# A change to a kernel

A Trainium2 kernel in Tile. Each change is traced through the code before it is run; then its result is given, and at the end why.

## The inputs

From the reference program:

~~~python
D_MODEL = 1024
BATCH = 1
SEQ = 1024
DEPTH = 1
CHUNK = 64
P_DIM = 256
SB_HEAD_DIM = 64
SB_WIDTH = 3 * D_MODEL // 8
SB_HEADS = SB_WIDTH // SB_HEAD_DIM
SB_QBLOCK = 128
ML_HEADS = 4
ML_WIDTH = 3 * D_MODEL // 8
ML_HEAD_DIM = ML_WIDTH // ML_HEADS
CONV_K = 4
SGU_WIDTH = D_MODEL - SB_WIDTH - ML_WIDTH
SGU_GROUPS = 4
SGU_GROUP_DIM = SGU_WIDTH // SGU_GROUPS
SGU_BLOCK = 128
IN_SPLITS = (SB_WIDTH, SB_WIDTH, SB_WIDTH, ML_WIDTH, ML_WIDTH, ML_WIDTH, ML_WIDTH, ML_HEADS, ML_HEADS, SGU_WIDTH, SGU_WIDTH)
N_IN = 3 * SB_WIDTH + 4 * ML_WIDTH + 2 * ML_HEADS + 2 * SGU_WIDTH
N_GROUPS = 4
EXPERTS_PER_GROUP = 8
N_EXPERTS = N_GROUPS * EXPERTS_PER_GROUP
TOP_K = 2
D_EXPERT = D_MODEL // 4
MOE_BLOCK = 512
EPS = 1e-6
kernel_name = "hymba_style_sb_mlstm_gmlp_hmoe_ple"
F32 = jnp.float32
~~~

The reference program's inputs, by name, type and shape:

~~~text
x: float32 [1, 1024, 1024]
p: float32 [1, 1, 1024, 256]
norm1_g: float32 [1, 1024]
w_in: float32 [1, 1024, 3208]
conv_w: float32 [1, 4, 768]
conv_b: float32 [1, 768]
igate_b: float32 [1, 4]
fgate_b: float32 [1, 4]
mnorm_g: float32 [1, 384]
sb_out_g: float32 [1, 384]
sgu_ln_g: float32 [1, 256]
sgu_ln_b: float32 [1, 256]
sgu_w: float32 [1, 4, 128, 128]
sgu_b: float32 [1, 4, 128]
sgu_out_g: float32 [1, 256]
w_out: float32 [1, 1024, 1024]
norm2_g: float32 [1, 1024]
router_gw: float32 [1, 1024, 4]
router_gb: float32 [1, 4]
router_ew: float32 [1, 1024, 32]
router_eb: float32 [1, 32]
w_gate: float32 [1, 32, 1024, 256]
w_up: float32 [1, 32, 1024, 256]
w_down: float32 [1, 32, 256, 1024]
ple_norm_g: float32 [1, 1024]
ple_gate_w: float32 [1, 1024, 1024]
ple_proj_w: float32 [1, 256, 1024]
final_g: float32 [1024]
~~~

## The kernel

This version passes the check below. Parts that the changes do not touch are left out, as marked.

~~~python
import math
from contextlib import ExitStack
import concourse.bass as bass
import concourse.tile as tile
from concourse import mybir
from concourse.bass import ds
from concourse.masks import make_identity
from concourse._compat import with_exitstack
F32 = mybir.dt.float32
F16 = mybir.dt.float16
I32 = mybir.dt.int32
AF = mybir.ActivationFunctionType
OP = mybir.AluOpType
AX = mybir.AxisListType
PSUM = bass.MemoryType.PSUM
DRAM = bass.MemoryType.DRAM
P = 128
S = 1024
D = 1024
NT = S // P
KT = D // P
EPS = 1e-6
SW = 64.0
ISW = 1.0 / SW
HA = 6
DA = 64
WA = HA * DA
HM = 4
DM = 96
WM = HM * DM
WU = 256
NG = 4
CQA, CKA, CVA = 0, 384, 768
CQB, CKB, CVB, COB = 1152, 1536, 1920, 2304
CUC = 2696
NE = 32
EPG = 8
DE = 256
CAP = 128
BIG = 1 << 20
NB = WM + 8
NWS2 = 5
NWS3 = 4
EARLY = 6
NX = 3
NH = 3
WAKE = 40
SHIFT = ()
MMP = ("mid", "mm")
AFTERW = 1
HS = 16.0
RMS = (2, "mid")
NORM = (2, "late")
EMB = (2, "mid")
TURN = (0, "up")
PPD = "emb"
OUT = "up"
# ... lines 58 to 69 stand in the diff
def add(k, *ops): _p[k] += ops
for t, (L, C) in enumerate(TILES):
    add((L, "turned"), ("load", t))
    add((L + RMS[0], RMS[1]), ("rms", t))
    add((L + NORM[0], NORM[1]), ("norm", t))
    add((L + EMB[0], EMB[1]), ("embed", t))
    add((C + TURN[0], TURN[1]), ("turned", t))
    for i in range(2):
        add((C + i, MMP[i]), ("mm", t, i))
        add((C + i, PPD), ("emb", t, i))
        add((C + i, "gate"), ("gate", t, i), ("square", t, i), ("gained", t, 512 * i, 512 * i + 512))
    add((C + 2, OUT), ("out", t))
# ... lines 82 to 88 stand in the diff
def hybrid_kernel(ctx, tc, x, p, norm1_g, w_in, conv_w, conv_b, igate_b, fgate_b, mnorm_g, sb_out_g,
                  sgu_ln_g, sgu_ln_b, sgu_w, sgu_b, sgu_out_g, w_out, norm2_g,
                  router_gw, router_gb, router_ew, router_eb, w_gate, w_up, w_down,
                  ple_norm_g, ple_gate_w, ple_proj_w, final_g, out, dbg=None, stop=99):
    nc = tc.nc
    dbg = dbg or {}
    def pool(c, name, bufs=1, side="left", space=None):
        kw = {"space": space} if space is not None else {"side": side, "reuse_waits": "tile"}
        return c.enter_context(tc.tile_pool(name=name, bufs=bufs, **kw))
    const = pool(ctx, "const")
    dram = pool(ctx, "dram", space=DRAM)
    ps = pool(ctx, "ps", 1, space=PSUM)
    small = pool(ctx, "small", 4)
    jk = const.tile([P, D], F16, name="jk")
    turn = {}
    def bank(which, name, dt=F32, n=512):
        i = turn.get(which, 0)
        turn[which] = i + 1
        b = which[i % len(which)]
        return ps.tile([P, n], dt, tag="b" + b, name=name)
    def tap(name, view, src):
        if name in dbg:
            nc.sync.dma_start(view(dbg[name]), src)
    def rows(src, n):
        return bass.AP(tensor=src.tensor, offset=src.offset, ap=[[0, P], [1, n]])
    def rsq(ms, n, cnt, name, tag):
        a = small.tile([P, n], F32, name=name + "a", tag=tag + "a")
        nc.vector.tensor_scalar(a, ms, 1.0 / cnt, EPS, op0=OP.mult, op1=OP.add)
        r = small.tile([P, n], F32, name=name + "r", tag=tag + "r")
        nc.gpsimd.tensor_tensor(r, a, nhalf[:, :n], op=OP.pow)
        return r
    def rnorm(src, n, name, tag):
        ms = small.tile([P, 1], F32, name=name, tag=tag + "m")
        nc.scalar.activation(jk[:, :n], src, AF.Square, accum_out=ms)
        return rsq(ms, 1, n, name, tag)
    def split(hi, lo, src, scale):
        nc.scalar.activation(hi, src, AF.Copy, scale=scale)
        nc.vector.scalar_tensor_tensor(lo, src, scale, hi, op0=OP.mult, op1=OP.subtract)
    def mm3(o, a, w, first, last):
        nc.tensor.matmul(o, a[0], w[0], start=first, stop=False)
        nc.tensor.matmul(o, a[0], w[1], start=False, stop=False)
        nc.tensor.matmul(o, a[1], w[0], start=False, stop=last)
    nc.scalar.preload_act_table_set("sigmoid_and_others")
    nhalf = const.tile([P, 8], F32, name="nhalf")
    nc.vector.memset(nhalf, -0.5)
    ident = const.tile([P, P], F32, name="ident")
    make_identity(nc, ident)
    identh = const.tile([P, P], F16, name="identh")
    nc.vector.tensor_copy(identh, ident)
    negm = const.tile([P, P], F16, name="negm")
    nc.vector.memset(negm, 0.0)
    nc.gpsimd.affine_select(negm, negm, pattern=[[-1, P]], compare_op=OP.is_gt, fill=-60000.0,
                            base=0, channel_multiplier=1)
    wc = const.tile([P, 2 * P], F32, name="wc")
    COLS = wc[:, P:].rearrange("p (n t h) -> p n t h", n=4, h=HM)
    wmask = wc[:, :P]
    nc.vector.memset(wmask, 0.0)
    nc.gpsimd.affine_select(wmask, wmask, pattern=[[1, P]], compare_op=OP.is_ge, fill=-1e30,
                            base=0, channel_multiplier=-1)
    tri = const.tile([P, P], F16, name="tri")
    nc.vector.memset(tri, 1.0)
    nc.gpsimd.affine_select(tri, tri, pattern=[[1, P]], compare_op=OP.is_gt, fill=0.0,
                            base=0, channel_multiplier=-1)
    ones = const.tile([P, P], F16, name="ones")
    nc.vector.memset(ones, 1.0)
    one1 = const.tile([P, 1], F32, name="one1")
    nc.vector.memset(one1, 1.0)
    gv = const.tile([P, 2, 64], F32, name="gv")
    gates = gv[:, 0].rearrange("p (q t h) -> p q t h", q=2, h=HM)
    vec = gv[:, 1]
    zqk = dram.tile([2 * WM, S], F32, name="zqk")
    zvb = dram.tile([S, HM * (DM + 1)], F32, name="zvb")
    zob = dram.tile([S, WM], F32, name="zob")
    zyc = dram.tile([S, WU], F32, name="zyc")
    mxd = dram.tile([NT * HM, P], F32, name="mxd")
    dcd = dram.tile([NT * HM, 1], F32, name="dcd")
    hn2s = dram.tile([S, 2 * D], F16, name="hn2s")
    h2s = dram.tile([S, D], F32, name="h2s")
    perm = dram.tile([S, 4], I32, name="perm")
    tab = dram.tile([S * NE, 4], I32, name="tab")
# ... lines 169 to 252 left out
    at = pool(cA, "at", 2, "right")
# ... lines 254 to 286 left out
    with ExitStack() as cx:
# ... lines 288 to 292 left out
        def load(t):
# ... lines 294 to 299 left out
        def turned(t):
# ... lines 301 to 328 left out
        load(0)
        nc.scalar.dma_start(g1, rows(norm1_g, D))
        with tc.manual_schedule(engines=FOUR):
            awake(48)
            WV = load_w("wv", [(CVA, WA)], "wst4")
            load(1)
            root(0)
            norm(0)
            turned(0)
            for _ in split_w(WV):
                pass
            load(2)
# ... lines 341 to 344 left out
            for t in range(NT):
# ... lines 346 to 348 left out
                if t + 1 < NT:
                    turned(t + 1)
# ... lines 351 to 353 left out
                if t + 3 < NT:
                    load(t + 3)
# ... lines 356 to 429 left out
        live = []
# ... lines 431 to 520 left out
        be = mi[:, HM + R:2 * R + HM]
# ... lines 522 to 551 left out
        live = [fetch(0), fetch(1)]
# ... lines 553 to 557 left out
    class Step:
# ... lines 559 to 588 left out
        def turned(self):
# ... lines 590 to 629 left out
    class Rows:
        def __init__(self, c):
            self.c, self.sl, self.early, self.po = c, slice(c * P, c * P + P), c < 2, {}
        def tile(self, shape, tag, bufs=1):
# ... lines 634 to 737 left out
        def turned(self):
# ... lines 739 to 867 left out
        def slots(self, which="4"):
# ... lines 869 to 936 left out
    with tc.manual_schedule(engines=FOUR):
# ... lines 938 to 946 left out
        for s in range(NSLOT + 2):
# ... lines 948 to 985 left out
            stage(s - 3, "turned")
# ... lines 987 to 1047 left out
    class Expert:
# ... lines 1049 to 1052 left out
        def fetch(self, slot, a, q=nc.sync):
# ... lines 1054 to 1084 left out
        def turned(self):
# ... lines 1086 to 1121 left out
        def scatter(self):
            return nc.gpsimd.indirect_dma_start(
                out=h2s, out_offset=bass.IndirectOffsetOnAxis(ap=self.tb[:, 1:2], axis=0),
                in_=self.yo, in_offset=None, bounds_check=S - 1, oob_is_err=False, compute_op=OP.add)
        def run(self):
# ... lines 1127 to 1133 left out
            self.turned()
# ... lines 1135 to 1150 left out
            self.scatter()
# ... lines 1152 to 1156 left out
        def fetch(self, slot, a, q=nc.sync):
# ... lines 1158 to 1170 left out
    for e in range(NE):
# ... lines 1172 to 1175 left out
        parts += [(NE, a) for a in GW.get(e, ())]
# ... lines 1177 to 1283 left out
    with tc.manual_schedule(engines=FOUR):
        T[0].turned()
        T[2].decay()
        T[2].load_y()
        for s in range(2, NT + 1):
            at_(s, "scores")
            at_(s - 1, "turned")
# ... lines 1291 to 1398 left out
    with tc.If(over > CAP):
        with tc.tile_pool(name="ovc", bufs=1, side="right") as ovc:
            xo = ovc.tile([P, 2, KT, P], F16, name="xTo")
            late = ovc.tile([1, 1], F32, name="late")
            nc.vector.tensor_reduce(late, cnt[:, 1], axis=AX.X, op=OP.max)
            lateh = ovc.tile([1, 1], F16, name="lateh")
            nc.vector.tensor_scalar(lateh, late, 0.0, 2.0 * S, op0=OP.is_gt, op1=OP.mult)
            least = ovc.tile([1, S // CAP], I32, name="least")
            nc.gpsimd.iota(least, pattern=[[CAP, S // CAP]], base=0, channel_multiplier=0)
            nc.vector.tensor_scalar(least[:, 0:1], late, 0.0, float(S), op0=OP.is_le, op1=OP.mult)
# ... lines 1409 to 1421 left out
            pl = bank("4", "late")[:, :1]
# ... lines 1423 to 1429 left out
    def refill(e):
        while retired[0] < KEEP(e) and ready:
# ... lines 1432 to 1454 left out
        R.at = R.s[:, D + NT * NE:D + NT * NE + NT]
        nc.vector.tensor_reduce(R.at, w, axis=AX.X, op=OP.add)
# ... lines 1457 to 1483 left out
    class Gate:
# ... lines 1485 to 1491 left out
        def load(self, s=0, n=None):
# ... lines 1493 to 1501 left out
        def rms(self):
            ms = small.tile([P, 1], F32, name=f"ms{self.t}", tag="ms")
            nc.scalar.activation(jk, self.h3, AF.Square, accum_out=ms)
            self.r = rsq(ms, 1, D, f"rg{self.t}", "n3")
        def norm(self):
            nc.vector.tensor_scalar(self.hn, self.h3, self.r, None, op0=OP.mult)
        def embed(self, which="7"):
            pt = bank(which, f"ptr{self.t}")[:, :2 * P]
            for k in range(2):
                nc.tensor.transpose(pt[:, k * P:(k + 1) * P], self.pin[:, k * P:(k + 1) * P], ident)
            split(self.pT[:, 0], self.pT[:, 1], pt.rearrange("p (k t) -> p k t", k=2), 1.0)
        def turned(self, which="74"):
            for k0 in range(0, KT, 4):
                pt = bank(which[k0 // 4], f"h3t{self.t}{k0}")
                for k in range(4):
                    nc.tensor.transpose(pt[:, k * P:(k + 1) * P], self.hn[:, (k0 + k) * P:(k0 + k + 1) * P], ident)
                split(self.hT[:, 0, k0:k0 + 4], self.hT[:, 1, k0:k0 + 4], pt.rearrange("p (k t) -> p k t", t=P), HS)
        def mm(self, nh, which="7", cuts=(0, 512)):
            for a, b in zip(cuts, cuts[1:]):
                pg = bank(which, f"pgt{self.t}{nh}" + "b" * (a > 0))
                for k in range(KT):
                    mm3(pg[:, :b - a], (self.hT[:, 0, k], self.hT[:, 1, k]), [w[:, k % 4, nh * 512 + a:nh * 512 + b] for w in pg_[k // 4]],
                        k == 0, k == KT - 1)
                self.pgs[nh, a] = pg
        def emb(self, nh, which="4"):
            ns = slice(nh * 512, nh * 512 + 512)
            self.pd = bank(which, f"ppd{self.t}{nh}")
            for k in range(2):
                mm3(self.pd, (self.pT[:, 0, k], self.pT[:, 1, k]), (pw[0][:, 0, k, ns], pw[0][:, 1, k, ns]), k == 0, k == 1)
        def gate(self, nh, a=0, b=512):
            cs, ns = slice(a, b), slice(nh * 512 + a, nh * 512 + b)
            nc.scalar.activation(self.gt[:, cs], self.pgs[nh, a][:, :b - a], AF.Tanh, scale=0.5 * ISW / HS)
            nc.vector.scalar_tensor_tensor(self.gt[:, cs], self.gt[:, cs], 1.0, self.pd[:, cs], op0=OP.add, op1=OP.mult)
            nc.vector.scalar_tensor_tensor(self.h3[:, ns], self.gt[:, cs], 0.5 * ISW, self.h3[:, ns], op0=OP.mult, op1=OP.add)
        def square(self, nh, a=0, b=512):
            if nh == 0:
                self.sq = small.tile([P, 2], F32, name=f"sq{self.t}", tag="sq")
            nc.scalar.activation(jk[:, :b - a], self.h3[:, nh * 512 + a:nh * 512 + b], AF.Square, accum_out=self.sq[:, nh:nh + 1])
        def summed(self):
            self.ms = small.tile([P, 1], F32, name=f"ms{self.t}", tag="ms")
            nc.vector.tensor_scalar(self.ms, self.sq[:, 0:1], 1.0 / D, EPS, op0=OP.mult, op1=OP.add)
        def more(self):
            nc.vector.scalar_tensor_tensor(self.ms, self.sq[:, 1:2], 1.0 / D, self.ms, op0=OP.mult, op1=OP.add)
        def gained(self, a, b, eng=None):
            (eng or self.eng).tensor_tensor(self.h3[:, a:b], self.h3[:, a:b], fg[:, a:b], op=OP.mult)
        def last(self):
            self.r = small.tile([P, 1], F32, name="rl", tag="n4r")
            nc.gpsimd.tensor_tensor(self.r, self.ms, nhalf[:, :1], op=OP.pow)
            nc.vector.tensor_scalar(self.h3[:, 384:], self.h3[:, 384:], self.r, None, op0=OP.mult)
            nc.scalar.activation(self.h3[:, :384], self.h3[:, :384], AF.Copy, scale=self.r)
            self.away()
        def out(self):
            nc.vector.tensor_tensor(self.sq[:, 0:1], self.sq[:, 0:1], self.sq[:, 1:2], op=OP.add)
            self.r = rsq(self.sq[:, 0:1], 1, D, f"rf{self.t}", "n4")
        def send(self):
            if self.eng is nc.vector:
                nc.vector.scalar_tensor_tensor(self.h3, self.h3, self.r, fg, op0=OP.mult, op1=OP.mult)
            else:
                nc.vector.tensor_scalar(self.h3, self.h3, self.r, None, op0=OP.mult)
            self.away()
        def away(self):
            s_ = nc.gpsimd.indirect_dma_start(
                out=out[0], out_offset=bass.IndirectOffsetOnAxis(ap=order[:, self.t, 0:1], axis=0), in_=self.h3, in_offset=None)
            for o in outs:
                tc.declare_no_dep(s_.ins, o.ins, reason="distinct rows")
            outs.append(s_)
    added, seen_by = [], []
    G = [Gate(t) for t in range(NT)]
    def scatter(e):
        if e >= 0:
            added.append(E[e].scatter())
            for after, h_ in seen_by:
                if e > after:
                    tc.declare_no_dep(added[-1].ins, h_.ins, reason="rows of other tokens")
    def plan(e, point):
        for f, t, *a in PLAN.pop((e, point), ()):
            getattr(G[t], f)(*a)
    with tc.manual_schedule(engines=FOUR):
        nc.scalar.activation(jk[:, :1], vf32[:, n, 1, 2:3], AF.Silu)
        E[0].turned()
        E[0].split_d()
        for e in range(NE - 1):
            refill(e)
            scatter(e - 2)
            at_e(e + NX, "gather")
            if e == RANK:
                ranks()
            if RANK < e <= RANK + 4:
                reorder(2 * (e - RANK - 1), 2 * (e - RANK - 1) + 1)
            if e == RANK + 6:
                nc.gpsimd.dma_start(order, perm.rearrange("(t q) c -> q t c", q=P))
                nc.gpsimd.dma_start(fg, rows(final_g, D))
            E[e].up()
            plan(e, "up")
            E[e].act()
            E[e + 1].turned()
            if e == NE - 2:
                E[e + 1].dw = [w.rearrange("p (k n) -> p k n", k=2) for w in slot().bitcast(F16).rearrange("p (a n) -> a p n", a=2)]
                E[e + 1].split_d()
            if e - 1 in SHIFT:
                E[e - 1].split_d()
            plan(e, "turned")
            plan(e, "mm")
            at_e(e - 1, "down")
            if e == RANK:
                ranked()
            if e + 2 < NE:
                E[e + 2].split_g(0)
            plan(e, "mid")
            if e + 2 < NE:
                E[e + 2].split_g(1)
            plan(e, "late")
            E[e].hidden()
            plan(e, "emb")
            if e and e not in SHIFT:
                E[e].split_d()
            for a in GW.get(e - GLAG, ()):
                gate_w(a) if a < 4 else proj_w()
            if e in SETS:
                new_set()
            at_e(e - 1, "scaled")
            plan(e, "gate")
            plan(e, "end")
        a, z = NE - 2, NE - 1
        scatter(a - 1)
        E[z].up()
        E[z].act()
        G[5].embed("7")
        E[a].down()
        E[a].scaled()
        scatter(a)
        E[z].hidden()
        G[5].rms()
        G[5].norm()
        G[6].load(1)
        E[z].down()
        E[z].scaled()
        scatter(z)
        G[5].turned("01")
        G[7].load(0, 0)
        G[5].mm(0, "23")
        G[5].emb(0, "7")
        G[5].gate(0)
        G[5].square(0)
        G[6].embed("0")
        G[6].rms()
        G[6].norm()
        G[5].mm(1, "23")
        G[5].emb(1, "4")
        G[6].turned("01")
        G[5].gate(1)
        G[5].square(1)
        G[6].mm(0, "23")
        G[6].emb(0, "7")
        G[5].out()
        G[5].send()
        G[6].gate(0)
        G[6].square(0)
        G[7].embed("0")
        G[7].rms()
        G[7].norm()
        G[6].mm(1, "23")
        G[6].emb(1, "4")
        G[7].turned("01")
        G[6].gate(1)
        G[6].square(1)
        G[7].emb(0, "7")
        G[7].mm(0, "23")
        G[6].out()
        G[6].send()
        G[7].gate(0)
        G[7].square(0)
        G[7].emb(1, "4")
        G[7].summed()
        G[7].gained(0, 512)
        G[7].mm(1, "23", (0, CUT, 512))
        G[7].gate(1, 0, CUT)
        G[7].square(1, 0, CUT)
        G[7].more()
        G[7].gained(512, 512 + CUT)
        G[7].gate(1, CUT, 512)
        G[7].square(1, CUT, 512)
        G[7].gained(512 + CUT, D)
        G[7].more()
        G[7].last()
    assert not PLAN, PLAN
_INS = ['x', 'p', 'norm1_g', 'w_in', 'conv_w', 'conv_b', 'igate_b', 'fgate_b', 'mnorm_g', 'sb_out_g',
        'sgu_ln_g', 'sgu_ln_b', 'sgu_w', 'sgu_b', 'sgu_out_g', 'w_out', 'norm2_g',
        'router_gw', 'router_gb', 'router_ew', 'router_eb', 'w_gate', 'w_up', 'w_down',
        'ple_norm_g', 'ple_gate_w', 'ple_proj_w', 'final_g']
_OUTS = [((1, 1024, 1024), 'float32')]
def kernel(**inputs):
# ... lines 1694 to 1712 left out
~~~

## The check

Each version is built for the chip and then run in the instruction-level simulator with its race detector on. The run must end, and the outputs must be finite and agree with the reference within bounds. A version can fail by a data race, a semaphore race, a deadlock, NaN or inf, wrong values, a read of memory that it has not written, or a refusal by the build. The simulator fills memory that was never written with NaN and refuses most reads of bytes that still belong to an earlier tile. Tile gives a tile its slot at its first write; tiles of one tag take their slots in the order in which the code first writes them, while other ready work may be reordered; a deadlock over slots is found when the kernel is built.

## Change 1, to the kernel above

~~~diff
--- before.py
+++ after.py
@@ -58,12 +58,12 @@
 CUT = 320
 NDW = 2
 NYO = 2
-GW = {6: (0,), 7: (1,), 8: (2,), 9: (3,), 10: (4,)}
+GW = {8: (0,), 9: (1,), 10: (2,), 11: (3,), 12: (4,)}
 GLAG = 1
 TAIL = 4
 RANK = 2
-SETS = (9, 30)
-TILES = ((10, 13), (14, 17), (17, 21), (21, 24), (25, 28))
+SETS = (11, 30)
+TILES = ((12, 15), (14, 17), (17, 21), (21, 24), (25, 28))
 AFTER = (8, 12, 14, 19, 23, 28, 30)
 from collections import defaultdict
 _p = defaultdict(list)
@@ -82,7 +82,7 @@
     add((C + 2, "gate"), ("send", t))
 add((30, "turned"), ("load", 5))
 PLAN = dict(_p)
-KEEP = lambda e: min(8, max(0, e - 4))
+KEEP = lambda e: min(8, max(0, e - 6))
 HALVES = {3: (0,), 4: (1,), 5: (2,), 6: (3,), 7: (4, 5), 8: (6, 7)}
 FOUR = {mybir.EngineType.PE, mybir.EngineType.Activation, mybir.EngineType.DVE, mybir.EngineType.Pool}
 @with_exitstack
~~~

### Trace

1. The hunks, in order.
 - `GW` moves gate-weight parts 0 to 4 from experts 6..10 to 8..12. It touches `parts`, `gate_w`, `proj_w` and the weight slots.
 - `SETS` moves the first `new_set()` from e=9 to e=11.
 - `TILES[0]` goes from (10, 13) to (12, 15). It moves every planned call of `G[0]`: buffers `h3`, `pin`, `hn`, `hT`, `pT`, `gt`, and PSUM tags b7 and b4. The other tiles stay.
 - `KEEP` retires slots two experts later.

2. `GW`, `KEEP` and `SETS`: are weights and slots in time? With `GLAG = 1`, `gate_w(0)` ran at e=7 with KEEP(7)=3; it now runs at e=9 with KEEP(9)=9-6=3. The set was made at e=9 with KEEP 5, and is now made at e=11 with KEEP 5. `proj_w()` falls at e=13, before `("mm", 0, 0)` at (15, "mid") and `("emb", 0, 0)` at (15, "emb"). `load` of tile 0 at (12, "turned") follows the set made late in e=11. KEEP still reaches 8, at e=14. The bodies of `gate_w` and `new_set` are left out; the printed relative distances are unchanged.

3. Is tile 0 read before its tokens are complete? `scatter(e - 2)` has issued experts up to 10 by e=12, against `AFTER[0] = 8`. The later load has more scatters before it, so this one closes.

4. Expanded plan of tile 0 (L=12, C=15): load (12, turned), rms and embed (14, mid), norm (14, late), turned (15, up), mm 0 (15, mid), emb and gate (15), mm 1 (16, mm), emb (16, emb), gate 1 (16, gate), out (17, up), send (17, gate). Tile 1 (L=14, C=17): load (14, turned), rms and embed (16, mid), norm (16, late), turned (17, up), mm 0 (17, mid). Both tiles have work in trip 16.

5. Trip 16 on PSUM. The points follow as up, turned, mm, mid, late, emb, gate. `plan(e, "mm")` runs `G[0].mm(1)`, whose default is `which="7"`: `pg = bank(which, ...)` takes tag b7, and `ps = pool(ctx, "ps", 1, space=PSUM)` gives that tag one slot. Then `plan(e, "mid")` runs `G[1].embed()`, also `which="7"`: `pt = bank(which, f"ptr{self.t}")` wants the same slot. The reader of `pg` is the Tanh in `gate(1)`, at (16, "gate"), later in the code. Can `pt` get its slot before that Tanh? Its first write is `nc.tensor.transpose(pt[...], self.pin[...], ident)`, which must wait for the release of `pg`, so for the Tanh.

6. Can the Tanh run first? `with tc.manual_schedule(engines=FOUR)` covers PE, Activation, DVE and Pool, so the code's order is taken as each engine's order. On ScalarE, `embed` issues `split(...)`, whose `nc.scalar.activation(hi, src, AF.Copy, ...)` reads `pt`. It stands before the Tanh of `gate(1)`. The Trainium skill states that ScalarE's queue is strict FIFO. So Tanh stands behind split, split waits for the transpose, the transpose waits for the slot, and the slot waits for Tanh: a cycle. On DVE, the gate's later `scalar_tensor_tensor` also needs `pd`, written by `emb` at (16, "emb"), behind the stalled transpose on TensorE.

7. Does the old plan hold the same cycle? Bank 7 is held from mm to gate in trips C and C+1: 13, 14, 17, 18, 21, 22, 24, 25, 28, 29. Embeds fell at L+2: 12, 16, 19, 23, 27. None coincide. In the new plan the held trips begin 15, 16 and the embeds are 14, 16, 19, 23, 27; trip 16 alone coincides. In trip 14, the embed of tile 0 precedes any mm, so it is harmless.

8. Tile lifetimes. `("load", 2)` at (17, turned) now precedes `("send", 0)` at (17, gate), so tiles 0, 1 and 2 overlap, where formerly tile 0 was sent at trip 15. Whether `h3` has room for three is decided in `Gate.load`, which is left out. With two buffers this would be a second fault, wrong values or another blocked slot; it stays open and is not needed for the verdict.

9. Remaining places. `assert not PLAN` holds, since all new keys name trips up to 30 and points that are visited. No shape or operand changes, so no hardware rule on shapes or operands is newly at stake.

10. Weighing: the b7 cycle in trip 16 follows from code order and a single slot, whatever the data, and it would be met when the build assigns slots. The three-tile overlap is only possible and would come later. The forecast is a deadlock over the slot of bank 7.

Verdict before the run: it deadlocks (chance of passing: 5 in 100).

### Result

The version deadlocked.

~~~text
DeadlockException: Deadlock detected!
Tile ptr1_8516 (needed by I-8517, InstMatmult from kernel.py::1511) is waiting for a slot of tag 'b7' of pool 'ps' (bufs=1); all of that tag's slots are held by pgt01_8469.
If the tiles on a line above must be live at the same time, raise bufs= for their tag or give some of them another tag.
  line 1708, in kernel: with _tile.TileContext(nc) as tc:
~~~

## Trying a fix

Steps 5 and 6 found it: `ptr1_8516` is the `pt` of `G[1].embed()`, I-8517 its first transpose, and `pgt01_8469` the `pg` of `G[0].mm(1)`, holding the one slot of `b7` in trip 16 until the Tanh queued behind the embed's split. Step 8's overlap of three tiles needs mending too.

~~~diff
--- before.py
+++ after.py
@@ -64,5 +64,5 @@
 RANK = 2
 SETS = (11, 30)
-TILES = ((12, 15), (14, 17), (17, 21), (21, 24), (25, 28))
+TILES = ((12, 15), (15, 18), (18, 21), (21, 24), (25, 28))
 AFTER = (8, 12, 14, 19, 23, 28, 30)
 from collections import defaultdict
~~~

Bank 7 is now held in trips 15, 16, 18, 19, 21, 22, 24, 25, 28, 29, and the embeds fall at 14, 17, 20, 23, 27, so none meet. Load 1 follows embed 0, and load 2 at 18 follows send 0 at 17. The spacing of three trips repeats that of the old tiles 2 and 3. What remains open is the timing of weights, the set and later scatters in the left-out lines. Chance of passing: 85 in 100.

The patched version passed the check.

The pass confirms that the slot cycle is gone; the patched version was not run on a chip. The patch cures the fault. It keeps tile 0's shift and moves tile 1, and tile 2's load, rms, norm and embed, one trip later. The cause says the overlap "needs mending too": that guessed at `Gate.load`. The forecast's "spacing of three trips" fits only C, 21 and 24; loads stood four apart, 17 and 21.

## Why change 1 failed

The deciding rule comes from the code and the check's slot rule: with one slot per tag in `ps`, a later tile's first write waits for the release of the tile that holds the slot. Where the fixed engine order puts that later tile's work ahead of the holder's last reader, neither can proceed.

Before the change, spacing protected these lines: tile 0 held bank 7 in trips 13 and 14, and tile 1's embed came in trip 16.

On a chip. The build stops while the instructions are being ordered, so no program exists and nothing reaches a chip.

The trace in hindsight. Steps 5 and 6 decided it and hold: the single slot, the embed in trip 16, and the split ahead of the Tanh. Step 7's count names trip 16 alone, and in step 2 KEEP(9)=3, KEEP(11)=5 and `proj_w()` at e=13 recount correctly.

Step 6 took in-order issue from the name `manual_schedule`, whose body is not printed; the result fits it. Steps 2 and 8 rested partly on left-out bodies. Step 2's "the printed relative distances are unchanged" holds only among `GW`, `KEEP`, the first set and tile 0; the distances from these to tiles 1 to 4 and to the second set shrank by two trips. The pass bears out step 2 for the patched version, which keeps `GW`, `SETS` and `KEEP` as changed.

Step 8's overlap of three tiles is not settled. The patched version lacks it, since tile 0 is sent at (17, "gate") and tile 2 loads at (18, "turned").

Tile 2's entry had to move with tile 1's: with tile 1 in trips 18 and 19, an embed of tile 2 left at (19, "mid") would have met the same cycle.

To carry over. When a planned tile is shifted by some trips, list for each one-slot PSUM tag the trips from first write to last reader, and look for another tile's call on that tag placed in between. It deadlocks where the holder's last reader stands, in the fixed engine order or by its inputs, behind work that waits for that call's first write. Repeat the list for each further tile that the repair moves.
